# A change to a kernel

A Trainium2 kernel in raw Bass. Each change is traced through the code before it is run; then its result is given, and at the end why.

## The inputs

From the reference program:

~~~python
D_MODEL = 1024
BATCH = 1
SEQ = 512
DEPTH = 1
CTX_LEN = 256
GRID_W = 64
D_MIX = D_MODEL
D_ATTN = D_MIX // 2
D_CONV = D_MIX - D_ATTN
HEAD_DIM = 64
N_Q_HEADS = D_ATTN // HEAD_DIM
N_KV_HEADS = 2
GROUP = N_Q_HEADS // N_KV_HEADS
ROPE_AXIS_DIM = HEAD_DIM // 2
ROPE_THETA = 10000.0
Q_BLOCK = 128
CONV_WIDTH = 31
CONV_PAD = (CONV_WIDTH - 1) // 2
EPS = 1e-6
Q_LO, Q_HI = 0, D_ATTN
K_LO, K_HI = Q_HI, Q_HI + N_KV_HEADS * HEAD_DIM
V_LO, V_HI = K_HI, K_HI + N_KV_HEADS * HEAD_DIM
ZA_LO, ZA_HI = V_HI, V_HI + D_ATTN
GLU_LO, GLU_HI = ZA_HI, ZA_HI + 2 * D_CONV
ZC_LO, ZC_HI = GLU_HI, GLU_HI + D_CONV
D_IN = ZC_HI
N_MIXERS = 2
MIX_WIDTH = 3 * D_MODEL // 4
MEM_WIDTH = D_MODEL - MIX_WIDTH
MEM_HEADS = 4
MEM_HEAD_DIM = MEM_WIDTH // MEM_HEADS
MEM_TOKENS = 256
RWKV_HEADS = MIX_WIDTH // HEAD_DIM
DECAY_LORA = 64
ICLR_LORA = 64
GATE_LORA = 128
RWKV_COLS = 3 * MIX_WIDTH + DECAY_LORA + ICLR_LORA + GATE_LORA
RWKV_IN = RWKV_COLS + MEM_WIDTH
D_FF = 4 * D_MODEL
def setup_inputs(seed=0):
    out = dict(first_inputs(seed))
    for name, value in second_inputs(seed + 1).items():
        if name != "x":
            out[name + "_2"] = value
    return out
def setup_inputs(seed=0):
    import zlib
    import numpy as np
    out = dict(_drawn_inputs(seed))
    spreads = {}
    factors = {'ctx': 3.117,
     'b_mod': 2.964,
     'q_norm_w': 8.0,
     'k_norm_w': 8.0,
     'conv_b': 7.034,
     'conv_ln_w': 3.613,
     'conv_ln_b': 8.0,
     'b_pw': 5.864,
     'mem_norm_g_2': 8.0,
     'mem_q_norm_g_2': 8.0,
     'mem_k_norm_g_2': 8.0,
     'rw_w2_2': 4.837,
     'rw_a0_2': 3.578,
     'rw_k_k_2': 11.239,
     'rw_lnx_g_2': 11.696,
     'rw_lnx_b_2': 55.264,
     'norm_ffn_g_2': 3.637,
     'rw_r_k_2': 3.107}
    for name, (base, spread) in spreads.items():
        noise = np.random.default_rng([zlib.crc32(name.encode()), seed]).standard_normal(out[name].shape)
        drawn = base * np.exp(spread * noise) if base else spread * noise
        out[name] = jnp.asarray(drawn.astype(out[name].dtype))
    for name, factor in factors.items():
        out[name] = (out[name] * factor).astype(out[name].dtype)
    return out
~~~

## The kernel

This version passes the check below. Parts that the changes do not touch are left out, as marked.

~~~python
from contextlib import ExitStack
import numpy as np
import concourse.bass as bass
from concourse import mybir
F32 = mybir.dt.float32
F32R = mybir.dt.float32r
ALU = mybir.AluOpType
ACT = mybir.ActivationFunctionType
AX = mybir.AxisListType.X
P = 128
D = 1024
DK = D // P
# ... lines 13 to 15 left out
DH = 64
# ... lines 17 to 24 left out
C = 64
NC = S // C
G = 4
PARITIES = 2
HEADS = 2
LEVELS = (2, 4, 8, 16, 32)
# ... lines 31 to 135 left out
OWN_BUFFERS = 6
# ... lines 137 to 142 left out
def beside_chain(p, x):
    return f"{x}_{p + 2}" if p + 2 < NP else {"k": "qm0", "r": "qm1"}[x]
def norm_late(p):
    return 0 <= p < NP - 2
def beside_level(p, b):
    n = LEVELS.index(b)
    if p + 1 == NP:
# ... lines 150 to 156 stand in the diff
def split_beside(n):
    if n < OWN_BUFFERS + 2:
        return {1: [OWN_BUFFERS], 2: [OWN_BUFFERS + 1], 5: [OWN_BUFFERS + 2], 6: [OWN_BUFFERS + 3]}.get(n, [])
    return [n + 2] * (n + 2 < len(IN_BLOCKS))
def psum_order():
# ... lines 162 to 205 left out
    for u in range(STEPS + VALUE_LAG):
# ... lines 207 to 210 left out
        for h in range(2):
            if 0 <= t < STEPS:
                for x in range(2):
                    o.append((f"pt{t}_{h}_{x}", 1, TURN_BANKS.get((t, h), (4, 5))[x]))
# ... lines 215 to 226 left out
    def aside(*names):
        for n in names:
            o.append((n, 1, side_banks[0][side[0] % len(side_banks[0])]))
            side[0] += 1
    side_banks = [(4, 5)]
    def memory_unit(i):
        if i < MUNITS:
            aside(*(f"e{i}_{h}" for h in range(HEADS)))
        if 0 <= i - MAHEAD < MUNITS:
            aside(f"et{i - MAHEAD}")
# ... lines 237 to 239 left out
    add(*(f"{x}_0" for x in "kwAr"), "vmem", "v_0", "kks_0", "bon_0", *(f"{x}_1" for x in "wAkr"), "kks_1")
    for p in range(NP):
# ... lines 242 to 247 left out
        for n, b in enumerate(LEVELS):
# ... lines 249 to 252 left out
            ahead, behind = beside_level(p, b)
            aside(*ahead)
            if final:
# ... lines 256 to 262 stand in the diff
                memory_unit(MU_BEHIND[n])
        o.extend((f"wu_{p}_{h}", 1, h) for h in range(HEADS))
        if final:
            memory_unit(MU_SOLVE)
# ... lines 267 to 272 left out
        for n in CHAIN:
            aside(*(beside_chain(p, x) for x, lo, hi in BESIDE_CHAIN[n - 1] if lo == 0 and not final))
# ... lines 275 to 281 left out
        if p + 2 < NP:
            aside(f"kks_{p + 2}")
        elif not final:
            aside("hs9")
# ... lines 286 to 295 left out
def tiles(name):
# ... lines 297 to 299 left out
    if kind in ("xf", "mv", "wu", "h", "yh") and name.count("_") >= 1 or kind.startswith("y") and kind[1:].isdigit():
# ... lines 301 to 305 left out
    last, fulls, frees, at, plan = [None] * 8, [0] * 8, [0] * 8, 0, {}
# ... lines 307 to 310 left out
        before = []
# ... lines 312 to 317 left out
        at = here + n
    return plan
def last_product(block):
# ... lines 321 to 324 left out
    return {"k": "kc", "v": "v_lo", "pw0": "pw1",
            "pw1": "pw3"}.get(block, block)
def build(nc, small, tables, xT, ctxT, memT, weights, saved, outT):
    plan = psum_plan()
    with ExitStack() as ctx:
# ... lines 330 to 340 left out
        def sem(name):
            return ctx.enter_context(nc.semaphore(name))
# ... lines 343 to 363 left out
        psum = ctx.enter_context(nc.psum_tensor("psum", [P, 8 * S], F32))
# ... lines 365 to 377 left out
        at = 16 * S
# ... lines 379 to 395 left out
        at = 0
# ... lines 397 to 407 left out
        half = at
        TM, TAM, WU = (region(half + i * 2 * S, G, HEADS, 2 * C) for i in range(3))
        at = half + 6 * S
        XX_AT = at
        XX = region(at, 2, S); at += 2 * S
        NT, Y, TK, TV, MAK, MRK = (region(at + i * S, NC, C) for i in range(6)); at += 6 * S
# ... lines 414 to 418 left out
        XT, XN = (heads_first(XX[:, i, :].rearrange("p (n t) -> p n t", t=C)) for i in range(2))
        NT, Y, MAK, MRK = map(heads_first, (NT, Y, MAK, MRK))
        TK, TV = map(pairs_first, (TK, TV))
# ... lines 422 to 439 left out
        CATL = over("mixed_low", "work", half, P, DK, S)
# ... lines 441 to 462 left out
        assert half + DK * S <= 2 * FH_TILES * S and 2 * FH_TILES * S + 4 * D <= WORKW
# ... lines 464 to 478 left out
        def rows(half):
            return slice(half * DH, (half + 1) * DH)
# ... lines 481 to 484 left out
        def by_parity(name):
            return bank(name).rearrange("p (q n) -> p q n", q=PARITIES)
# ... lines 487 to 510 left out
        q_ready, k_ready = sem("q_ready"), sem("k_ready")
        q_high, q_low, k_high, k_low = map(sem, ("queries_high_ready", "queries_low_ready", "keys_high_ready", "keys_low_ready"))
        zeroed = sem("zeroed")
        filler_ready = sem("filler_zeroed")
        negmax, probs_scaled = sem("negmax_ready"), sem("probs_scaled")
        inverse_ready, last_gate = sem("inverse_sums_ready"), sem("last_gate_scaled")
        squares_added = sem("conv_squares_added")
        conv_out, conv_sq, conv_rs, conv_ln, conv_act = map(
            sem, ("conv_out", "conv_squares", "conv_rstd", "conv_normed", "conv_act"))
        x_pairs, x_scaled, ctx_ready = sem("x_squares_paired"), sem("x_scaled"), sem("ctx_modulated")
        ctx_scaled, ctx_summed = sem("ctx_scaled"), sem("ctx_squares_summed")
        mem_sq, mem_summed, mem_normed = sem("memory_squares"), sem("memory_squares_summed"), sem("memory_normed")
        memory_weights_in, low_rank_in = sem("memory_weights_in"), sem("low_rank_weights_in")
        x_pair_in = [sem(f"x_pair_in{j}") for j in range(DK // 2)]
# ... lines 525 to 545 left out
        def bank(name, w=None, rows=slice(0, P)):
            b, n = plan[name][:2]
            return psum[rows, b * S:b * S + (w or n * S)]
        def bank_on(name):
            return psum[:, plan[name][0] * S:8 * S]
        def is_full(name):
            return full[plan[name][0]], plan[name][2]
        def is_free(name):
            return free[plan[name][0]], plan[name][3]
# ... lines 555 to 560 left out
        def split_used(q):
            name = SPLIT[q]
            if not name.startswith("down"):
                return is_full({"k": "kx", "v": "vx"}.get(name, name))
# ... lines 565 to 569 left out
        def full_inc(ins, name):
            ins.then_inc(full[plan[name][0]], 1)
        def free_inc(ins, name):
            ins.then_inc(free[plan[name][0]], 1)
# ... lines 574 to 580 left out
        for n, (name, frees, _) in enumerate(sigmoids):
# ... lines 582 to 647 left out
        def _(pe):
            order = iter(psum_order())
            def take(name, w=None, rows=slice(0, P)):
                assert next(order)[0] == name, name
                for before in plan[name][4]:
                    pe.wait_ge(*is_free(before))
                return bank(name, w, rows)
# ... lines 655 to 658 left out
            def sum_over(name, src, n, w, each=None):
                out = take(name, w)
                for k in range(n):
                    if each:
                        pe.wait_ge(each[0], each[1] + k)
                    last = pe.matmul(out, tab("ones"), src(k), start=k == 0, stop=k == n - 1)
                full_inc(last, name)
            def project(block_name, name, src, w=S, each=None):
                wt = loaded(block_name)
                out = take(name, w)
                for k in range(DK):
                    if each:
                        pe.wait_ge(each[0], each[1] + k)
                    last = pe.matmul(out, wt[:, k * P:(k + 1) * P], src(k), start=k == 0, stop=k == DK - 1)
# ... lines 673 to 685 left out
            def in_product(block_name, name, each=None):
                full_inc(split_product(block_name, take(name), lambda k: UH[:, k, :], lambda k: UL[:, k, :],
                                       each=each), name)
            def one(name, stationary, moving, w=S):
                full_inc(pe.matmul(take(name, w), stationary, moving, start=True, stop=True), name)
# ... lines 691 to 715 left out
            outs = {}
# ... lines 717 to 921 left out
            for m in range(DK):
# ... lines 923 to 925 left out
                full_inc(split_product(f"out{m}", take(f"out{m}"), lambda k: OUTH[:, k, :], lambda k: OUTL[k][:],
                                       order=OUT_ORDER, each=gated_tile if m == 0 else None), f"out{m}")
            def memory_keys(i, lo, hi):
                if lo == 0:
                    outs[i] = take(f"kmem{i}", SM)
                for k in range(lo, hi):
                    last = pe.matmul(outs[i], MEMW[:, i, k * P:(k + 1) * P], MEM[:, k, :], start=k == 0, stop=k == DK - 1)
                if hi == DK:
                    full_inc(last, f"kmem{i}")
            def memory_values(lo, hi):
                if lo == 0:
                    outs["vmem"] = take("vmem")
                for n in range(lo, hi):
                    t, k = divmod(n, DK)
                    last = pe.matmul(outs["vmem"][:, t * SM:(t + 1) * SM], MEM[:, k, t * P:(t + 1) * P],
# ... lines 941 to 955 left out
            for x in ("wdad", "gd"):
                full_inc(split_product(x, take(x), lambda k: UHX[:, k, :], lambda k: UL[:, k, :],
                                       each=pair_tile if x == "wdad" else None), x)
                head_sums(6 if x == "wdad" else 7, SM)
            def memory_unit(i):
# ... lines 961 to 972 left out
                if 0 <= v < MUNITS:
                    j, qt = v // MTILES, v % MTILES
                    if qt == 0:
                        outs["mo"] = take(f"mo{j}")
                    pe.wait_ge(*is_free(f"et{v}"))
                    for t in range(MT):
                        for h in range(HEADS):
                            last = pe.matmul(outs["mo"][rows(h), qt * P:(qt + 1) * P],
# ... lines 981 to 985 left out
            def project_part(name, lo, hi):
                x = name[0]
                if lo == 0:
                    outs[x] = take(name)
                last = split_product(name, outs[x], lambda k: UHX[:, k, :], lambda k: UL[:, k, :], order=range(lo, hi),
# ... lines 991 to 997 left out
            def rounded_sum(name, high, low):
                out = take(name)
# ... lines 1000 to 1008 left out
            def bonus_sum(p):
                if p < 1:
                    pe.wait_ge(bonus_in, p + 1)
                    one(f"bon_{p}", tab("heads"), T2)
                else:
                    pe.wait_ge(bonus_low, p)
                    rounded_sum(f"bon_{p}", BOH, BOL)
            def gn_mean(p):
                if norm_late(p):
                    pe.wait_ge(mean_low, p + 1)
                    rounded_sum(f"gm_{p}", NORMH, MEANL)
                    return
                pe.wait_ge(*is_free(f"yh_{p}"))
                one(f"gm_{p}", tab("heads"), CAT[:, p, :])
# ... lines 1023 to 1031 left out
            def turn_pairs(name, src):
                out = take(name).rearrange("p (c n) -> p c n", c=G)
                for c in range(G):
                    last = pe.transpose(out[:, c, :], src[:, 2 * c:2 * c + 2, :], tab("ident"))
                full_inc(last, name)
            QH = [(q, h) for q in range(PARITIES) for h in range(HEADS)]
            def flipped_products(p):
                a, b = AR[p % 2][:, 0], B[p % 2]
                take(f"nf_{p}")
# ... lines 1041 to 1048 left out
            def key_products(name, p, x):
                take(name)
# ... lines 1051 to 1057 left out
            def times_inverse_both(p, b):
                names = [f"y{b}_{p}_{h}" for h in range(HEADS)]
                outs = [take(name, G * C).rearrange("p (c t) -> p c t", c=G) for name in names]
                for c in range(G):
                    for q in range(PARITIES):
                        for h in range(HEADS):
                            ins = pe.matmul(outs[h][rows(q ^ h), c, :], NT[rows(1 - q), h, c, :],
# ... lines 1065 to 1067 left out
            def times_inverse(name, h):
                out = take(name, G * C).rearrange("p (c t) -> p c t", c=G)
                for c in range(G):
                    for q in range(PARITIES):
# ... lines 1072 to 1075 left out
            def inverse_update(name, h):
                take(name)
                out = bank(name).rearrange("p (k c t) -> p k c t", k=2, t=C)
                for c in range(G):
                    for q in range(PARITIES):
                        for k in range(2):
                            if k == 0:
                                ins = pe.matmul(out[rows(q), 0, c, :], Y[rows(q), h, c, :], XT[rows(q), h, c, :],
                                                start=True, stop=True)
                            else:
                                ins = pe.matmul(out[rows(1 - q), 1, c, :], XT[rows(q), h, c, :], Y[rows(q), h, c, :],
# ... lines 1087 to 1089 left out
            def last_update(name, h):
                out = take(name, G * C).rearrange("p (c t) -> p c t", c=G)
                for c in range(G):
                    for q in range(PARITIES):
                        ins = pe.matmul(out[rows(q), c, :], Y[rows(q), h, c, :], XT[rows(q), h, c, :],
                                        start=True, stop=True)
                        if c == G - 1:
                            full_inc(ins, name)
# ... lines 1098 to 1119 stand in the diff
                for c in range(G):
                    for q, h in QH:
                        ins = pe.matmul(out[rows(h), q, c, :], WU[rows(q), c, h, 0:C], TM[rows(q), c, h, :],
                                        start=True, stop=True)
                        if c == G - 1:
                            full_inc(ins, f"gr_{p}")
            def two_terms(name, first, second):
                take(name)
# ... lines 1128 to 1143 left out
            def next_state(p, n):
                out = take(f"h_{p}_{n}", C)
# ... lines 1146 to 1161 left out
            for p in range(NP):
# ... lines 1163 to 1169 left out
                for x, src in (("ta", AR[p % 2][:, 0]), ("tb", B[p % 2]), ("tk", KD[p % 2]), ("tv", v3)):
                    if x == "tv":
                        pe.wait_ge(*is_free(f"v_{p}"))
                    turn_pairs(f"{x}_{p}", src)
                prev = None
                for b in LEVELS:
# ... lines 1176 to 1184 left out
                    if p == NP - 1:
# ... lines 1186 to 1191 left out
                        memory_unit(MU_AMID.get(LEVELS.index(b)))
# ... lines 1193 to 1209 left out
                    if p == NP - 1:
                        memory_unit(MU_BEHIND.get(LEVELS.index(b)))
                    else:
# ... lines 1213 to 1219 left out
                            bonus_sum(p + 1)
                        if b == LEVELS[-1]:
                            project_part(beside_chain(p, "k"), 0, 2)
# ... lines 1223 to 1231 stand in the diff
                else:
                    memory_unit(MU_SOLVE)
                for h in range(HEADS):
                    pe.wait_ge(*is_free(f"wu_{p}_{h}"))
# ... lines 1236 to 1240 left out
                two_terms(f"f_{p}", (lambda q, c, h: TM[rows(q), c, h, 0:C], lambda q, c, h: WU[rows(q), c, h, C:2 * C]),
                          (lambda q, c, h: TK[rows(q), c, h, :], lambda q, c, h: TV[rows(q), c, h, :]))
                pe.wait_ge(*is_free(f"ka_{p}"))
                two_terms(f"yu_{p}", (lambda q, c, h: WU[rows(q), c, h, C:2 * C], lambda q, c, h: TM[rows(q), c, h, C:2 * C]),
                          (lambda q, c, h: TV[rows(q), c, h, :], lambda q, c, h: MRK[rows(q), h, c, :]))
                for n in CHAIN:
# ... lines 1247 to 1249 left out
                    elif n > CHAIN[0]:
                        for x, lo, hi in BESIDE_CHAIN[n - 1]:
                            project_part(beside_chain(p, x), lo, hi)
# ... lines 1253 to 1258 left out
                    if n == CHAIN[1]:
                        pe.wait_ge(zeroed, 3)
                        pe.wait_ge(*is_free(f"gr_{p}"))
                        yh = take(f"yh_{p}")
# ... lines 1263 to 1276 left out
            def mixed_part(m, lo, hi):
                out = bank(f"mix{m}") if lo else take(f"mix{m}")
# ... lines 1279 to 1295 left out
            for h in range(HALVES):
                for m in range(h * FH_TILES, (h + 1) * FH_TILES):
                    full_inc(split_product(f"up{m}", take(f"up{m}"), lambda k: UH[:, k, :], lambda k: UL[:, k, :],
# ... lines 1299 to 1302 left out
                for m in range(DK):
                    out = take(f"down{h}_{m}")
# ... lines 1305 to 1314 left out
        def _(act):
# ... lines 1316 to 1320 left out
            def rms(name, out, w, scale, eps, done):
                act.wait_ge(*is_full(name))
                free_inc(act.activation(out, bank(name, w), ACT.Ln, bias=eps, scale=scale), name)
                act.wait_ge(*is_free(name))
                act.activation(out, out, ACT.Exp, scale=-0.5).then_inc(done, 1)
            def sigmoid(name, src, out=None, bias=0.0, scale=-1.0, rows=slice(0, P)):
                sigmoid_start(name, src, bias, scale, rows)
                sigmoid_end(name, out, rows)
            def sigmoid_start(name, src, bias=0.0, scale=-1.0, rows=slice(0, P)):
# ... lines 1330 to 1332 left out
                act.activation(SG[rows, n % 2, :], src, ACT.Exp, bias=bias, scale=scale).then_inc(exp_done[0], 1)
# ... lines 1334 to 1342 left out
            def head_squares(name, w=S, weight=None, rot_before=None):
# ... lines 1344 to 1346 left out
                if weight is not None:
                    if rot_before is not None:
                        act.wait_ge(*is_free(rot_before))
                    free_inc(act.activation(QW[:, 0:w], bank(name, w), ACT.Copy, scale=weight), name)
            def head_rstd(name, w=S):
                n = head_at[name]
                if n >= 2:
                    act.wait_ge(*heads[n - 2][1])
                rms(f"hs{n}", HR[:, n % 2, 0:w], w, 1.0 / DH, EPS, head_rs)
            def copy_out(name, out, w=None, src=None):
                act.wait_ge(*is_full(name))
                free_inc(act.activation(out, bank(name, w) if src is None else src, ACT.Copy), name)
            act.preload_act_table_set("natural_log_exp_and_others")
            act.wait_ge(small_in, 16)
            act.activation(SILU_E, cols("cc", 0, 2 * DK), ACT.Exp, scale=-1.0).then_inc(c_exp, 1)
            act.wait_ge(c_den, 1)
# ... lines 1363 to 1367 left out
            def weights_high(q):
# ... lines 1369 to 1382 left out
                act.activation(wsplit(q)[0], room_of(b), ACT.Copy).then_inc(w_high, 1)
            def modulated_rows(k):
# ... lines 1385 to 1388 left out
                copy_out(f"m{k}", MODROW[:, k % 2 * P:(k % 2 + 1) * P], P)
# ... lines 1390 to 1409 left out
            def first_taps(i):
# ... lines 1411 to 1415 left out
                act.activation(CTS[i % 2], GLU[:, i, 1:1 + S], ACT.Copy, scale=w[1]).then_inc(conv_begun, 1)
            for n, x in enumerate(IN_BLOCKS):
# ... lines 1418 to 1438 left out
                if x == "v":
                    copy_out("vx", RS[:, 0, :])
                    flat = VT.rearrange("p a b -> p (a b)")
                if x == "q0":
                    copy_out("v_hi", flat[:, SC:SKEYS], S)
# ... lines 1444 to 1449 left out
                if x == "q1":
                    act.wait_ge(*is_free("kc"))
                    act.activation(KH[:], KTT, ACT.Copy).then_inc(k_high, 1)
                if SPLIT_AT["q0"] + 1 < n <= SPLIT_AT["q0"] + 1 + NQ:
                    j = n - SPLIT_AT["q0"] - 2
                    act.wait_ge(q_ready, j + 1)
                    act.activation(QHI[:, j, :], QD[:, j, :], ACT.Copy).then_inc(q_high, 1)
# ... lines 1457 to 1459 left out
            def exp_scores(i, out, name, w):
                free_inc(act.activation(out, bank(name, w), ACT.Exp,
                                        bias=NEGMAX[:, i % 4:i % 4 + 1],
                                        accum_out=ROWSUM[:, i % 4:i % 4 + 1]), name)
            def exp_pair(u, h):
                i = 2 * u + h
                act.wait_ge(negmax, i + 1)
                if i >= PROBS:
                    before = i - PROBS
                    act.wait_ge(*is_full(f"pt{before // 2}_{before % 2}_1"))
                exp_scores(i, PR[i % PROBS], f"s{u}_{h}", SKEYS)
            def turned_out(t, h):
                for x in range(2):
                    copy_out(f"pt{t}_{h}_{x}", PT[:, (2 * t + h) % TURNED, x * TURN_HALF * P:(x + 1) * TURN_HALF * P],
                             TURN_HALF * P)
            act.wait_ge(q_low, NQ)
            for u in range(STEPS + TURN_LAG):
# ... lines 1477 to 1484 left out
                if u == 2:
                    copy_out("v_lo", flat[:, 0:SC], SC)
                    copy_out("gate_m", MODROW)
# ... lines 1488 to 1499 left out
            for k in OUT_ORDER:
# ... lines 1501 to 1503 left out
                act.activation(OUTH[:, k, :], CAT[:, k, :], ACT.Copy).then_inc(out_high, 1)
# ... lines 1505 to 1518 left out
            for k in range(DK):
                act.wait_ge(normed, 1 + k)
                act.activation(UHX[:, k, :], U[:, k, :], ACT.Copy).then_inc(u_high, 1)
# ... lines 1522 to 1524 left out
            def shift_start(name, n, out):
                act.wait_ge(*is_full(name))
                act.activation(out, bank(name), ACT.Copy, scale=MU1[:, n:n + 1]).then_inc(partial, 1)
# ... lines 1528 to 1537 left out
            def memory_unit(i):
# ... lines 1539 to 1546 left out
                if 0 <= i - MAHEAD < MUNITS:
                    copy_out(f"et{i - MAHEAD}", MPT[(i - MAHEAD) % 2], HEADS * SM)
            def values_out(p):
                copy_out(f"yu_{p}", CAT[:, p, :].rearrange("p (c q t) -> p q c t", c=G, q=PARITIES),
                         src=by_parity(f"yu_{p}")[:, :, 0:G * C].rearrange("p q (c t) -> p q c t", c=G))
# ... lines 1552 to 1556 left out
            def pair_inputs(p):
# ... lines 1558 to 1574 left out
                else:
                    link(act.activation(HS[:, 0, :], K0, ACT.Square, scale=col("k_k", p)))
                    act.activation(KKH[:], HS[:, 0, :], ACT.Copy).then_inc(kk_high, 1)
# ... lines 1578 to 1583 left out
            def pair_values(p):
                if p:
                    act.wait_ge(*is_full(f"tv_{p - 1}"))
                    act.wait_ge(*is_free(f"bon_{p - 1}"))
                shift_start(f"v_{p}", MU_PAIR + 3 * p + 2, V0)
            def bonus_rounded(p):
                act.wait_ge(bonus_in, p + 1)
                act.wait_ge(*is_full(f"bon_{p - 1}"))
                act.activation(BOH[:], T2, ACT.Copy).then_inc(bonus_high, 1)
            def mean_rounded(p):
# ... lines 1594 to 1596 left out
                act.activation(NORMH[:], CAT[:, p, :], ACT.Copy).then_inc(mean_high, 1)
            def gate_out(p):
# ... lines 1599 to 1601 left out
                free_inc(act.activation(GG, bank(f"gg_{p}"), ACT.Copy), f"gg_{p}")
            def gn_squares(p):
                act.wait_ge(*is_free(f"gm_{p}"))
                if norm_late(p):
                    link(act.activation(HS[:, 1, :], CAT[:, p, :], ACT.Square))
                    act.activation(NORMH[:], HS[:, 1, :], ACT.Copy).then_inc(norm_high, 1)
# ... lines 1608 to 1611 left out
            def mixed_high(k):
                act.activation(CATH[:, k, :], CAT[:, k, :], ACT.Copy).then_inc(cat_high, 1)
# ... lines 1614 to 1619 left out
            copy_out("vmem", VMEM.rearrange("p a b -> p (a b)"))
            key_norm(1)
            act.activation(HEADS_R[:], tab("heads"), ACT.Copy).then_inc(heads_rounded, 1)
            for p in range(NP):
# ... lines 1624 to 1626 left out
                    act.wait_ge(*is_full(f"yu_{p - 1}"))
                for x, out in (("ta", TAM[:, :, :, 0:C]), ("tb", TM[:, :, :, 0:C]), ("tk", TK), ("tv", TV)):
                    copy_out(f"{x}_{p}", out, src=bank(f"{x}_{p}").rearrange("p (c h t) -> p c h t", c=G, h=HEADS))
                if p and p + 1 < NP:
# ... lines 1631 to 1638 stand in the diff
                        gn_rstd(p - 1)
                    if norm_late(p - 1) and b == LEVELS[2]:
                        gate_out(p - 1)
# ... lines 1642 to 1649 stand in the diff
                            for n in range(NP - 2):
                                if norm_late(n):
                                    act.wait_ge(gated, n + 1)
# ... lines 1653 to 1655 left out
                        memory_unit(MU_BEHIND.get(LEVELS.index(b)))
                    if p + 1 < NP and b == LEVELS[1]:
                        bonus_rounded(p + 1)
                        pair_values(p + 1)
                if p + 2 < NP:
                    pair_start(p + 2)
# ... lines 1662 to 1669 stand in the diff
                    if p == NP - 1:
                        memory_unit(MU_SOLVE)
                    values_out(p)
# ... lines 1673 to 1686 left out
            for q in range(SPLIT_AT["mix0"], len(SPLIT)):
                name = SPLIT[q - 1]
                if name.startswith("mix"):
# ... lines 1690 to 1692 left out
                    act.activation(UH[:, m, :], X[:, m, :], ACT.Copy, scale=col("g_ffn", m)).then_inc(u_high, 1)
                if name.startswith("up"):
# ... lines 1695 to 1701 left out
                    act.activation(FH[:, t, :], FS[:, t, :], ACT.Copy).then_inc(h_high, 1)
# ... lines 1703 to 1705 left out
        def _(vec):
# ... lines 1707 to 1749 left out
            def modulation_columns(g, i, bias):
# ... lines 1751 to 1754 left out
                free_inc(vec.tensor_tensor(out, turned, b, ALU.add), f"{g}_t")
# ... lines 1756 to 1763 left out
            def modulated_columns(k):
# ... lines 1765 to 1767 left out
                free_inc(vec.tensor_tensor(MOD[:, 0:2, k, :], turned, b.to_broadcast([P, 2, 2]), ALU.add), f"mt{k}")
# ... lines 1769 to 1787 left out
            for half in (4, 2, 1):
                ins = vec.tensor_tensor(CTXSQ[:, 0:half, :], CTXSQ[:, 0:half, :], CTXSQ[:, half:2 * half, :], ALU.add)
                if half > 1:
# ... lines 1791 to 1794 left out
            def glu(i):
                s = sigmoid_of(f"g{i}")
                vec.wait_ge(*is_full(f"a{i}"))
                free_inc(vec.tensor_tensor(GLU[:, i, PAD:PAD + S], bank(f"a{i}"), s, ALU.mult), f"a{i}")
# ... lines 1799 to 1810 left out
            def rotary(n):
                link(vec.tensor_tensor(T1, QW[:], tab("cos"), ALU.mult))
                vec.wait_ge(*is_full(f"rot{n}"))
                free_inc(vec.tensor_tensor(T2, bank(f"rot{n}"), tab("sin"), ALU.mult), f"rot{n}")
# ... lines 1815 to 1836 left out
            for n, x in enumerate(IN_BLOCKS):
                behind = split_beside(n) if n == OWN_BUFFERS else []
                for q in split_beside(n):
                    if q not in behind:
# ... lines 1841 to 1852 left out
                if x == "k":
# ... lines 1854 to 1859 left out
                    free_inc(scaled_product(KTT[:, 0:SC], bank("kc", SC), col("kn"), HR[:, 1, 0:SC]), "kc")
# ... lines 1861 to 1872 left out
                if x[0] == "z":
                    s = sigmoid_of(x)
                    out = ZC if x[1] == "c" else ZA
                    free_inc(vec.tensor_tensor(out[:, int(x[2]), :], bank(x), s, ALU.mult), x)
                if x in ("a2", "g2"):
                    half = "ag".index(x[0]) * DK // 2
                    context_scaled(half, half + DK // 2)
                taps = convolve_on(taps, more)
                for q in behind:
                    weights_low(q)
            def divide(i):
                at = 2 * i % 4
                for h in range(HEADS):
                    vec.wait_ge(*is_free(f"e{i}_{h}"))
                link(vec.reciprocal(ROWINV[:, at:at + 2], ROWSUM[:, at:at + 2]))
                for h in range(HEADS):
# ... lines 1889 to 1894 stand in the diff
                i = 2 * u % 4
                vec.reciprocal(INVERSE[:, 2 * u:2 * u + 2], ROWSUM[:, i:i + 2]).then_inc(inverse_ready, 1)
            def times_inverse_sums(j, x):
                vec.wait_ge(*is_full(f"spread{j}"))
                ins = vec.tensor_tensor(x, bank(f"spread{j}"), x, ALU.mult)
                free_inc(ins, f"spread{j}")
                return ins
            def gated_heads(j):
                vec.wait_ge(*is_full(f"o{j}"))
                free_inc(vec.tensor_tensor(CAT[:, j, :], bank(f"o{j}"), ZA[:, j, :], ALU.mult), f"o{j}")
            def turned_out(t, h):
                for x in (1, 0):
                    vec.wait_ge(*is_full(f"pt{t}_{h}_{x}"))
                    free_inc(vec.tensor_copy(PT[:, (2 * t + h) % TURNED, x * TURN_HALF * P:(x + 1) * TURN_HALF * P],
                                             bank(f"pt{t}_{h}_{x}", TURN_HALF * P)), f"pt{t}_{h}_{x}")
            def gated_conv(n):
                vec.wait_ge(*is_full(f"pw{n}"))
                free_inc(scaled_product(CAT[:, NQ + n, :], bank(f"pw{n}"), col("b_pw", n), ZC[:, n, :], ALU.add),
                         f"pw{n}")
            vec.wait_ge(*is_free("za3"))
            for u in range(STEPS + VALUE_LAG):
# ... lines 1916 to 1922 left out
                if u == 9:
# ... lines 1924 to 1926 left out
                    free_inc(ins, "cmean")
# ... lines 1928 to 1975 left out
            for m in range(DK):
# ... lines 1977 to 1979 left out
                free_inc(scaled_sum(X[:, m, :], bank(f"out{m}"), MOD[:, 2, m, 0:1], X[:, m, :]), f"out{m}")
# ... lines 1981 to 1993 left out
            def normalise(n, row, gain, behind=None):
                vec.wait_ge(rstd, n)
                for k in range(DK + 1):
                    if k < DK:
                        scaled_product(U[:, k, :], X[:, k, :], col(gain, k), RS[:, row, :]).then_inc(normed, 1)
                    if k and behind:
                        behind(k - 1)
# ... lines 2001 to 2006 left out
            free_inc(shift_end("wdad", 1, MU_WDAD, T1), "wdad")
# ... lines 2008 to 2013 left out
            free_inc(shift_end("gd", 2, MU_GD, T2), "gd")
            weights_low(SPLIT_AT["gd"] + 2)
            denominator("gd_sig")
            for i in range(2):
                vec.wait_ge(head_rs, 7 + i)
                free_inc(scaled_product(KMEM[:, i, :], bank(f"kmem{i}", SM), col("mkn"), HR[:, i, 0:SM]), f"kmem{i}")
            def memory_queries(i):
                vec.wait_ge(head_rs, 9 + i)
                free_inc(scaled_product(QM[:, i, :], bank(f"qm{i}"), MQN8, HR[:, i, :]), f"qm{i}")
            def memory_heads(j):
                vec.wait_ge(*is_full(f"mo{j}"))
                free_inc(vec.tensor_copy(CAT[:, NP + j, :], bank(f"mo{j}")), f"mo{j}")
# ... lines 2026 to 2035 left out
            def pair_input(p, x):
                i = "krv".index(x)
                free_inc(shift_end(f"{x}_{p}", 3 + 3 * p + i, MU_PAIR + 3 * p + i, (K0, R0, V0)[i]), f"{x}_{p}")
# ... lines 2039 to 2062 left out
            def least_norm(p):
                vec.wait_ge(*is_full(f"kks_{p}"))
                free_inc(vec.tensor_scalar(HR[:, 0, :], bank(f"kks_{p}"), KK_LEAST, None, ALU.max), f"kks_{p}")
            def bonus(p):
# ... lines 2067 to 2069 left out
                vec.wait_ge(*is_full(f"bon_{p}"))
                free_inc(vec.tensor_tensor(BV[p % len(BV)], bank(f"bon_{p}"), V0, ALU.mult), f"bon_{p}")
# ... lines 2072 to 2098 left out
            def gn_centre(p):
                vec.wait_ge(*is_full(f"gm_{p}"))
                free_inc(scaled_sum(CAT[:, p, :], bank(f"gm_{p}"), -1.0 / DH, CAT[:, p, :]), f"gm_{p}")
# ... lines 2102 to 2112 left out
            def gate(p):
# ... lines 2114 to 2120 left out
                free_inc(vec.tensor_tensor(o, bank(f"gg_{p}"), o, ALU.mult), f"gg_{p}")
# ... lines 2122 to 2146 left out
            for p in range(NP):
                vec.wait_ge(*is_full(f"nf_{p}"))
                vec.tensor_tensor(NT, flipped(f"nf_{p}")[:, :, 0], mask("before", HEADS, G), ALU.mult)
                free_inc(vec.tensor_tensor(XN, flipped(f"nf_{p}")[:, :, 1], mask("m1", HEADS, G), ALU.mult), f"nf_{p}")
                vec.wait_ge(*is_full(f"na_{p}"))
                link(vec.tensor_tensor(XT, by_head(f"na_{p}")[:, :, :, 0], mask("m1t", HEADS, G), ALU.mult))
                x3 = XX.rearrange("p k (n t) -> p (k n) t", t=C)
                vec.tensor_tensor(x3, x3, mask("eye", 2 * NC), ALU.add).then_inc(x_first, 1)
                free_inc(vec.tensor_tensor(TM[:, :, :, C:2 * C].rearrange("p c h t -> p h c t"),
# ... lines 2156 to 2160 left out
                for b in LEVELS:
                    if p + 1 < NP and b == LEVELS[2]:
                        pair_input(p + 1, "v")
                    for h in range(HEADS):
# ... lines 2165 to 2169 left out
                        else:
                            for half in range(2):
                                ins = vec.tensor_tensor(Y[rows(half), h], y[rows(1 - half)], m[rows(1 - half)], ALU.mult)
                        free_inc(ins, name)
                    if p == NP - 1 and b == LEVELS[0]:
                        gn_centre(p - 1)
                    if b == LEVELS[0 if p == NP - 1 else 1]:
                        vec.wait_ge(*is_full(f"ka_{p}"))
                        vec.tensor_tensor(MAK, by_head(f"ka_{p}")[:, :, :, 0], mask("before", HEADS, G), ALU.mult)
                        free_inc(vec.tensor_tensor(MRK, by_head(f"ka_{p}")[:, :, :, 1], mask("upto", HEADS, G),
                                                   ALU.mult), f"ka_{p}")
                    if p == NP - 1:
# ... lines 2182 to 2187 stand in the diff
                            bonus_rest(p + 1)
                        if b == LEVELS[3]:
                            decayed_a(p + 1)
                        if b == LEVELS[4]:
                            decayed_b(p + 1)
                    for h in range(HEADS):
# ... lines 2194 to 2204 left out
                        free_inc(vec.tensor_tensor(old, new, old, ALU.add), name)
# ... lines 2206 to 2218 left out
                    if p == NP - 1:
                        memory_unit(MU_BEHIND.get(LEVELS.index(b)))
                    if p + 1 < NP and b == LEVELS[3]:
                        scaled_b(p + 1)
# ... lines 2223 to 2228 stand in the diff
                        gn_finish(p - 1)
                        gate(p - 1)
                    if late:
# ... lines 2232 to 2238 left out
                vec.tensor_tensor(by_pair(GT), gr[:, :, :, 0:C], mask("eye", PARITIES, G), ALU.add).then_inc(gt_ready, 1)
                vec.wait_ge(*is_full(f"f_{p}"))
                elc = ELC[p % 2].rearrange("p (c q) -> p q c", q=PARITIES)[:, :, :, None].to_broadcast([P, PARITIES, G, C])
                free_inc(vec.tensor_tensor(by_pair(FB), by_parity(f"f_{p}")[:, :, 0:G * C].rearrange(
                    "p q (c t) -> p q c t", c=G), elc, ALU.mult), f"f_{p}")
                free_inc(vec.tensor_tensor(by_pair(RP), gr[:, :, :, C:2 * C], by_pair(AR[p % 2][:, 1]),
                                           ALU.add), f"gr_{p}")
                for n in CHAIN:
# ... lines 2247 to 2250 left out
                    free_inc(scaled_sum(H[:, n + 1, :], bank(name, C), ELC[p % 2][:, n:n + 1], FB[:, n, :]), name)
# ... lines 2252 to 2274 left out
                free_inc(vec.tensor_tensor(CAT[:, p, :], bank(f"yh_{p}"), CAT[:, p, :], ALU.add), f"yh_{p}")
# ... lines 2276 to 2290 left out
            for q in range(SPLIT_AT["mix0"], len(SPLIT) + 1):
                name = SPLIT[q - 1]
                if name.startswith("mix"):
                    m = int(name[3:])
                    vec.wait_ge(*is_full(name))
                    free_inc(vec.tensor_tensor(X[:, m, :], bank(name), X[:, m, :], ALU.add), name)
# ... lines 2297 to 2303 left out
                if name.startswith("up"):
# ... lines 2305 to 2309 left out
                    free_inc(scaled_product(FS[:, t, :], bank(name), 0.0, RS[:, 1, :], ALU.max), name)
# ... lines 2311 to 2313 left out
                if name.endswith(f"_{DOWN_BLOCKS - 1}"):
# ... lines 2315 to 2317 left out
                    free_inc(vec.tensor_tensor(X[:, m, :], bank(product), X[:, m, :], ALU.add), product)
                if SPLIT_AT[f"mix{PAIR_MIX + 1}"] <= q < len(SPLIT) - 1:
                    weights_low(q + 1)
def tables_of_shapes():
# ... lines 2322 to 2324 left out
    half = DH // 2
    freq = (10000.0 ** (-(np.arange(0, half, 2, dtype=np.float32)) / np.float32(half))).astype(np.float32)
    pos = np.where((dim < half)[:, None], (tok // GRID_W)[None, :], (tok % GRID_W)[None, :]).astype(np.float32)
    ang = pos * freq[dim % (half // 2)][:, None]
# ... lines 2329 to 2331 left out
    for d in range(P):
        if d % half < half // 2:
            rot[d + half // 2, d] = -1.0
            rot[d, d + half // 2] = 1.0
# ... lines 2336 to 2354 left out
def stationary(w, rows=None):
# ... lines 2356 to 2422 left out
        at = (A_AT if name[0] == "a" else G_AT) + int(name[1]) * P
# ... lines 2424 to 2427 left out
    two = np.concatenate
# ... lines 2429 to 2434 left out
    vec = {
        "norm_w": columns(a["norm_w"][0]), "b_shift": columns(b_mod[0:D]), "b_scale": columns(b_mod[D:2 * D]),
        "b_gate": columns(b_mod[2 * D:]), "qn": columns(two([a["q_norm_w"][0]] * 2)),
        "kn": columns(two([a["k_norm_w"][0]] * 2)), "conv_b": columns(a["conv_b"][0]),
        "ln_w": columns(a["conv_ln_w"][0]), "ln_b": columns(a["conv_ln_b"][0]), "b_pw": columns(a["b_pw"][0]),
        "conv_w": conv_w.T.reshape(CK, P, TAPS).transpose(1, 0, 2).reshape(P, -1),
# ... lines 2441 to 2462 left out
~~~

## The check

Each version is built for the chip and then run in the instruction-level simulator with its race detector on. The run must end, and the outputs must be finite and agree with the reference within bounds. A version can fail by a data race, a semaphore race, a deadlock, NaN or inf, wrong values, a read of memory that it has not written, or a refusal by the build. The simulator fills memory that was never written with NaN and refuses most reads of bytes that still belong to an earlier tile. The race detector takes semaphore waits and drains, with what follows from them, as order. Queue order serves between TensorE's matmuls and transposes, except in the row-tile case below; on another engine it does not order a compute instruction's write after an earlier compute instruction's read, whatever the distance. It also counts as data races, when nothing orders them, two engines on one PSUM bank and 32-partition quadrant, reads included; two matmuls from different row tiles of one tiling mode into one bank and quadrant; and two Pool instructions in which different Q7 cores both read or both write the same 16 partitions, the cores being counted from each operand's start partition. A wait on an engine's compute instruction covers its earlier compute instructions. Most reads of SBUF or PSUM bytes last written under another tensor's name are refused, padding included.

## Change 1, to the kernel above

~~~diff
--- before.py
+++ after.py
@@ -150,7 +150,7 @@
         return {0: [f"gm_{p - 1}"], 1: [f"gv_{p - 1}"], 3: [f"gg_{p - 1}"]}.get(n, []), []
     ahead = {1: [f"v_{p + 1}"], 2: [f"gg_{p - 1}"] * (p > 0), 3: [f"gv_{p - 1}"] * (p > 0),
              4: [f"w_{p + 2}", f"A_{p + 2}"] * (p + 2 < NP)}.get(n, [])
-    behind = {0: [f"gm_{p - 1}"] * (p > 0), 2: [f"mv_{p}"], 3: [f"bon_{p + 1}"], 4: [beside_chain(p, "k")]}.get(n, [])
+    behind = {0: [f"gm_{p - 1}"] * (p > 0), 2: [f"mv_{p}_{h}" for h in range(HEADS)], 3: [f"bon_{p + 1}"], 4: [beside_chain(p, "k")]}.get(n, [])
     return ahead, behind
 QZ_BLOCKS = [f"q{j}" for j in range(NQ)] + [f"zc{i}" for i in range(CK)] + [f"za{j}" for j in range(NQ)]
 CTX_TILE = 5
@@ -256,7 +256,7 @@
                 if n in MU_AMID:
                     memory_unit(MU_AMID[n])
                 if b == LEVELS[2]:
-                    aside(f"mv_{p}")
+                    aside(*(f"mv_{p}_{h}" for h in range(HEADS)))
             o.extend(update)
             aside(*behind)
             if final and n in MU_BEHIND:
@@ -1098,22 +1098,23 @@
             def masked_values(p):
                 pe.wait_ge(*is_free(f"ka_{p}"))
                 pe.wait_ge(*is_free(f"tv_{p}"))
-                out = take(f"mv_{p}").rearrange("p (h c t) -> p h c t", h=HEADS, c=G)
-                for c in range(G):
-                    for h in range(HEADS):
-                        for q in range(PARITIES):
-                            ins = pe.matmul(out[rows(q), h, c, :], MAK[rows(q), h, c, :], TV[rows(q), c, h, :],
-                                            start=True, stop=True)
-                            if (c, h) == (G - 1, HEADS - 1):
-                                full_inc(ins, f"mv_{p}")
-            def solve(p, h):
-                out = take(f"wu_{p}_{h}").rearrange("p (c n) -> p c n", c=G)
+                outs = [take(f"mv_{p}_{h}", G * C).rearrange("p (c t) -> p c t", c=G) for h in range(HEADS)]
                 for c in range(G):
                     for q in range(PARITIES):
-                        ins = pe.matmul(out[rows(q), c, :], XT[rows(q), h, c, :], TAM[rows(q), c, h, :],
-                                        start=True, stop=True)
-                        if c == G - 1:
-                            full_inc(ins, f"wu_{p}_{h}")
+                        for h in range(HEADS):
+                            ins = pe.matmul(outs[h][rows(q ^ h), c, :], MAK[rows(q), h, c, :], TV[rows(q), c, h, :],
+                                            start=True, stop=True)
+                            if c == G - 1:
+                                full_inc(ins, f"mv_{p}_{h}")
+            def solve(p):
+                outs = [take(f"wu_{p}_{h}").rearrange("p (c n) -> p c n", c=G) for h in range(HEADS)]
+                for c in range(G):
+                    for q in range(PARITIES):
+                        for h in range(HEADS):
+                            ins = pe.matmul(outs[h][rows(q ^ h), c, :], XT[rows(q), h, c, :], TAM[rows(q), c, h, :],
+                                            start=True, stop=True)
+                            if c == G - 1:
+                                full_inc(ins, f"wu_{p}_{h}")
             def transitions(p):
                 take(f"gr_{p}")
                 out = by_parity(f"gr_{p}").rearrange("p q (c n) -> p q c n", c=G)
@@ -1223,9 +1224,9 @@
                     prev = b
                 for h in range(HEADS):
                     pe.wait_ge(*is_free(f"ta_{p}"))
-                    pe.wait_ge(*is_free(f"mv_{p}"))
+                    pe.wait_ge(*is_free(f"mv_{p}_{h}"))
                     pe.wait_ge(*is_free(f"xf_{p}_{h}"))
-                    solve(p, h)
+                solve(p)
                 if p + 1 < NP:
                     for x, lo, hi in BESIDE_CHAIN[0]:
                         project_part(beside_chain(p, x), lo, hi)
@@ -1631,8 +1632,8 @@
                     key_norm(p + 1)
                 for b in LEVELS:
                     if b == LEVELS[3] and p + 1 < NP:
-                        copy_out(f"mv_{p}", TAM[:, :, :, C:2 * C],
-                                 src=bank(f"mv_{p}").rearrange("p (h c t) -> p c h t", c=G, h=HEADS))
+                        copy_out(f"mv_{p}_0", TAM[:, :, 0, C:2 * C],
+                                 src=bank(f"mv_{p}_0", G * C).rearrange("p (c t) -> p c t", c=G))
                     if p and b == LEVELS[0]:
                         gn_squares(p - 1)
                     if p and b == LEVELS[3 if norm_late(p - 1) else 1]:
@@ -1642,8 +1643,8 @@
                     if p == NP - 1:
                         memory_unit(MU_AMID.get(LEVELS.index(b)))
                         if b == LEVELS[2]:
-                            copy_out(f"mv_{p}", TAM[:, :, :, C:2 * C],
-                                     src=bank(f"mv_{p}").rearrange("p (h c t) -> p c h t", c=G, h=HEADS))
+                            copy_out(f"mv_{p}_0", TAM[:, :, 0, C:2 * C],
+                                 src=bank(f"mv_{p}_0", G * C).rearrange("p (c t) -> p c t", c=G))
                             for m in range(PAIR_MIX):
                                 weights_high(SPLIT_AT[f"mix{m}"])
                             act.wait_ge(*is_free(f"gr_{NP - 2}"))
@@ -1662,8 +1663,7 @@
                 if p == NP - 1:
                     act.wait_ge(*is_free(f"gg_{NP - 2}"))
                     mixed_high(NP - 2)
-                for h in range(HEADS):
-                    copy_out(f"wu_{p}_{h}", WU[:, :, h, :], src=bank(f"wu_{p}_{h}").rearrange("p (c n) -> p c n", c=G))
+                copy_out(f"wu_{p}_0", WU[:, :, 0, :], src=bank(f"wu_{p}_0").rearrange("p (c n) -> p c n", c=G))
                 if p + 2 < NP:
                     pair_inputs(p + 2)
                 else:
@@ -1889,6 +1889,12 @@
                     probs = MPR[i % (MAHEAD + 1)][:, h * SM:(h + 1) * SM]
                     ins = vec.tensor_scalar(probs, probs, ROWINV[:, at + h:at + h + 1], None, ALU.mult)
                 ins.then_inc(probs_scaled, 1)
+            def second_head_values(p):
+                vec.wait_ge(*is_full(f"mv_{p}_1"))
+                mv = bank(f"mv_{p}_1", G * C).rearrange("p (c t) -> p c t", c=G)
+                for half in range(2):
+                    ins = vec.tensor_copy(TAM[rows(half), :, 1, C:2 * C], mv[rows(1 - half)])
+                free_inc(ins, f"mv_{p}_1")
             def invert_pair(u):
                 for h in range(2):
                     vec.wait_ge(*is_free(f"s{u}_{h}"))
@@ -2182,6 +2188,8 @@
                         memory_unit(MU_AMID.get(LEVELS.index(b)))
                     if late and b == LEVELS[1]:
                         changed_key(late)
+                    if b == LEVELS[3]:
+                        second_head_values(p)
                     if p + 1 < NP:
                         if b == LEVELS[2]:
                             unit_key(p + 1)
@@ -2223,6 +2231,11 @@
                         bonus(p + 1)
                 def by_pair(x):
                     return x.rearrange("p (c q) t -> p q c t", q=PARITIES)
+                vec.wait_ge(*is_full(f"wu_{p}_1"))
+                wu = bank(f"wu_{p}_1").rearrange("p (c n) -> p c n", c=G)
+                for half in range(2):
+                    ins = vec.tensor_copy(WU[rows(half), :, 1, :], wu[rows(1 - half)])
+                free_inc(ins, f"wu_{p}_1")
                 if p + 1 < NP:
                     weights_after(p + 1, "v")
                     if norm_late(p - 1):
~~~

### Trace

1. The hunks, in order.
- `beside_level`: at level index 2, `mv_{p}` becomes two side-bank names, `mv_{p}_0` and `mv_{p}_1`.
- `psum_order`: the same split for the final pair at `LEVELS[2]`.
- `masked_values`: one PSUM name per head, width `G * C` = 256, output rows `rows(q ^ h)`, `full_inc` at `c == G - 1`. `solve(p)` now takes both `wu_{p}_{h}` (banks 0 and 1) and also writes `rows(q ^ h)`.
- PE loop: waits on `is_free(f"mv_{p}_{h}")`, then one `solve(p)`.
- ACT, two places: copies only `mv_{p}_0` into `TAM[:, :, 0, C:2 * C]`.
- ACT: copies only `wu_{p}_0` into `WU[:, :, 0, :]`.
- DVE: new `second_head_values`, two copies into `TAM[rows(half), :, 1, C:2 * C]`.
- DVE: calls it at `b == LEVELS[3]`.
- DVE: two copies from `wu_{p}_1` into `WU[rows(half), :, 1, :]` after the level loop.

2. Layout. For h = 0, `q ^ h` = q, so ACT's straight copy puts parity q on `rows(q)`. For h = 1, parity 0 lands on partitions 64-127 and parity 1 on 0-63. The copy for half 0 reads `mv[rows(1)]`, which is parity 0, into `rows(0)`; half 1 reads `mv[rows(0)]`, parity 1, into `rows(1)`. The `wu` copies do the same. Shapes agree: [64, 4, 64] for mv, [64, 4, 128] for wu. Each copy has one fp32 PSUM input and an SBUF output, both starting at partition 0 or 64. The values are placed correctly.

3. Row tiles. Do matmuls of different row tiles meet in one bank and quadrant? For each c the order is (q0,h0), (q0,h1), (q1,h0), (q1,h1). Bank of h0: row tile 0 writes partitions 0-63, row tile 64 writes 64-127. Bank of h1: row tile 0 writes 64-127, row tile 64 writes 0-63. `aside` steps through `side_banks[0]`, so the two mv names get different banks (4 and 5 in some order for pairs 0 to 4); wu uses 0 and 1. Each bank and quadrant has one row tile, which closes it inside both functions. Every matmul has `start=True, stop=True`, so no sum depends on cleared bits.

4. Semaphore counts. `full_inc` fires at c = 3 for q = 0 and 1: two increments per name for mv and wu. The old mv also gave two (`(c, h) == (G - 1, HEADS - 1)` over both q). In `tiles`, the test `kind in ("xf", "mv", "wu", "h", "yh") and name.count("_") >= 1` still matches `mv_0_1`; the value returned is left out. Each name has one `free_inc`, for head 1 on the second DVE copy, and the check lets a wait on an instruction cover that engine's earlier ones. Counts per name are unchanged in form.

5. Bank parity. Each added `aside` name flips banks 4 and 5 for the side names behind it, in pairs 0 to 4. All engines resolve banks through `plan`, and `take` waits on `plan[name][4]`. How `before` is built is left out.

6. New waits, deadlock on PE and DVE, pair 0. The side sequence is `v_1` (index 1), `mv_0_0`, `mv_0_1` (behind index 2), `bon_1` (behind index 3), `w_2`, `A_2`, `k_2`. With alternation `mv_0_0` follows the bank before `v_1`, `mv_0_1` follows `v_1`, `bon_1` follows `mv_0_0`, `w_2` follows `mv_0_1`.
- `v_1` is freed by DVE `pair_input(p + 1, "v")` at the start of `LEVELS[2]`, ahead of PE's take.
- `mv_0_0` is freed by ACT at the start of `LEVELS[3]`, before PE's `bon_1`.
- `mv_0_1` is freed by DVE in `LEVELS[3]`, after the y16 products. PE issued mv behind level 8, so the wait is met, and `w_2` is taken at index 4.

For p ≥ 1, `gv_{p-1}` follows `mv_p_0` and `bon_{p+1}` follows `mv_p_1`; both frees precede them. No cycle here.

7. Final pair. The plan order at index 2 is `memory_unit(MU_AMID[2])` if present, `mv_0`, `mv_1`, the update, then `memory_unit(MU_BEHIND[2])` if present, and at index 3 `gg_{p-1}` ahead, then `memory_unit(MU_AMID[3])`. DVE frees `mv_p_1` only in `LEVELS[3]`, after y16 and after its own `memory_unit(MU_AMID.get(3))`.
- If `MU_BEHIND` has key 2, `e{i}_1` takes the bank of `mv_p_1` behind level 8. PE then waits on a DVE copy that sits after DVE's wait for y16, which PE issues later: a cycle.
- Otherwise `gg` follows `mv_p_0`, and `e{i}_0` of `MU_AMID[3]` follows `mv_p_1`. DVE's memory unit, placed before `second_head_values`, would wait for that product if it reads it: also a cycle.

`MU_AMID`, `MU_BEHIND` and DVE's `memory_unit` are left out, so this stays possible and unproven. It could be met only in the last pair.

8. Write after read on `TAM` head 1, now written by DVE. The earlier reader is PE `solve(p - 1)`. DVE waits on `is_full(f"mv_{p}_1")`, raised by later matmuls, and the Trainium skill, "PSUM — Partial Sum Buffer", states that matmuls start and complete in program order. The read in `solve(p)` follows `pe.wait_ge(*is_free(f"mv_{p}_{h}"))` for both heads. For `WU` head 1, `is_full(f"wu_{p}_1")` covers the reads of pair p − 1 by `transitions` and `two_terms`, and `pe.wait_ge(*is_free(f"wu_{p}_{h}"))` orders the new reads.

9. Waits lost with the removed ACT blocks. ACT no longer waits on `wu_{p}_1`. It now waits on `wu_{p}_0`, whose last increment is (c3, q1, h0), one matmul before the end of `solve`. The old wait covered every read of `TAM` and `XT` in the solve. The last matmul (c3, q1, h1) reads `TAM[rows(1), 3, 1, :]`. ACT's next write there is the copy of `ta_{p+1}`, behind `is_full(f"ta_{p+1}")`, a later PE product, so it is covered. ACT's wait on `mv_{p}_0` likewise stops short of the last read of `TV`; the `tv_{p+1}` copy waits on its own later `is_full`. DVE's rewrites of `XT` and `MAK` wait on `na_` and `ka_` of the next pair.

10. Moved PE waits. `solve` now waits for both heads' `xf` and `mv` frees before any matmul. Those frees come from ACT and DVE level work that does not depend on `wu`. Banks 0 and 1 are read by ACT and DVE separately, as are the two banks of mv; no two engines share a bank.

11. Weighing. No fault is certain from the printed lines. The one possible fault is the cycle of step 7, which needs a memory unit taking a side bank between the final mv and DVE's late copy. The final pair has only two side banks and places memory units amid and behind levels, so this is a real risk, but the keys are not printed. The riskiest new access is DVE's write to `TAM[rows(half), :, 1, C:2 * C]`, closed by `vec.wait_ge(*is_full(f"mv_{p}_1"))` and PE's `is_free` wait. The forecast is a pass by a narrow margin, with deadlock in the last pair as the alternative.

Verdict before the run: it passes the check (chance of passing: 52 in 100).

### Result

The version passed the check.

## Why change 1 passed

A near version failed with a data race:

~~~text
PsumBankConflict: PSUM bank conflict (core 0): PE WRITE(psum) and the earlier PE WRITE(psum) both use PSUM bank 5, partitions 64-95, and nothing orders them: the earlier instruction is PE instruction #2034 and engine PE is only synchronized with PE instructions through #2000. PSUM collision: two Tensor Engine matmuls from different row tiles (stationary operands at SBUF partitions 0 and 64, tiling mode 64x64) write the same PSUM bank quadrant (partitions 64-127 and 64-127) without ordering. The PE array runs different row tiles of one tiling mode concurrently; on trn2 this is NRT error 1004 (PSUM_COLLISION) at 4 or more fp32 columns per matmul and silently wrong sums at 1-2 columns.
[cut]
~~~

From that version to this one (the hunks that bear on the fault; 6 others are left out):

~~~diff
--- before.py
+++ after.py
@@ -151,5 +151,5 @@
     ahead = {1: [f"v_{p + 1}"], 2: [f"gg_{p - 1}"] * (p > 0), 3: [f"gv_{p - 1}"] * (p > 0),
              4: [f"w_{p + 2}", f"A_{p + 2}"] * (p + 2 < NP)}.get(n, [])
-    behind = {0: [f"gm_{p - 1}"] * (p > 0), 2: [f"mv_{p}"], 3: [f"bon_{p + 1}"], 4: [beside_chain(p, "k")]}.get(n, [])
+    behind = {0: [f"gm_{p - 1}"] * (p > 0), 2: [f"mv_{p}_{h}" for h in range(HEADS)], 3: [f"bon_{p + 1}"], 4: [beside_chain(p, "k")]}.get(n, [])
     return ahead, behind
 QZ_BLOCKS = [f"q{j}" for j in range(NQ)] + [f"zc{i}" for i in range(CK)] + [f"za{j}" for j in range(NQ)]
@@ -257,5 +257,5 @@
                     memory_unit(MU_AMID[n])
                 if b == LEVELS[2]:
-                    aside(f"mv_{p}")
+                    aside(*(f"mv_{p}_{h}" for h in range(HEADS)))
             o.extend(update)
             aside(*behind)
@@ -1100,12 +1099,12 @@
                 pe.wait_ge(*is_free(f"ka_{p}"))
                 pe.wait_ge(*is_free(f"tv_{p}"))
-                out = take(f"mv_{p}").rearrange("p (h c t) -> p h c t", h=HEADS, c=G)
+                outs = [take(f"mv_{p}_{h}", G * C).rearrange("p (c t) -> p c t", c=G) for h in range(HEADS)]
                 for c in range(G):
                     for q in range(PARITIES):
                         for h in range(HEADS):
-                            ins = pe.matmul(out[rows(q ^ h), h, c, :], MAK[rows(q), h, c, :], TV[rows(q), c, h, :],
+                            ins = pe.matmul(outs[h][rows(q ^ h), c, :], MAK[rows(q), h, c, :], TV[rows(q), c, h, :],
                                             start=True, stop=True)
-                        if c == G - 1:
-                            full_inc(ins, f"mv_{p}")
+                            if c == G - 1:
+                                full_inc(ins, f"mv_{p}_{h}")
             def solve(p):
                 outs = [take(f"wu_{p}_{h}").rearrange("p (c n) -> p c n", c=G) for h in range(HEADS)]
~~~

The easiest place to break is `masked_values`, where consecutive matmuls take stationary operands from `rows(q)`, SBUF partitions 0 or 64, and write `rows(q ^ h)`. The rule is in the message and in the Trainium skill, "PSUM — Partial Sum Buffer": different row tiles of one tiling mode may not write one bank and quadrant without synchronization.

The near version kept one bank, `take(f"mv_{p}")`, with `out[rows(q ^ h), h, c, :]`. There (q0, h1) from row tile 0 and (q1, h0) from row tile 64 both write partitions 64-127, back to back. This fits the message: bank 5, a side bank, "partitions 64-127 and 64-127", operands "at SBUF partitions 0 and 64". The message names no function and numbers only the earlier of the two matmuls, #2034; the printed hunks remove exactly such a pair.

The passing version keeps it right with `outs = [take(f"mv_{p}_{h}", G * C)... for h in range(HEADS)]`, and `aside` gives the two names different banks. In head 0's bank, row tile 0 writes 0-63 and row tile 64 writes 64-127; in head 1's bank the halves swap. Each quadrant has one row tile. The original kernel was protected by `out[rows(q), h, c, :]`. `solve` stays safe the same way, through banks 0 and 1. The chip is not run.

The trace in hindsight. Step 3 decided it: one bank per head leaves one row tile per quadrant, exactly what the near version lacked. Step 7's cycle in the final pair rested on left-out lines (`MU_AMID`, `MU_BEHIND`, DVE's `memory_unit`); the run ended, so the passing version does not have it in the simulator. Step 11's statement that the final pair has only two side banks is not shown either: `aside` reads `side_banks[0]`, and lines of `psum_order` that could reassign it are left out. Steps 4 and 5 rested on the left-out value of `tiles` and on how `before` is built; the result settles both. Step 6 placed most of PE's takes and DVE's y waits from the plan order, those lines being left out; no deadlock arose there.

To carry over. When matmuls are reordered and their output partitions are crossed against the operand partitions, as with `rows(q ^ h)`, list for each PSUM bank and quadrant which row tiles write it. More than one row tile of one tiling mode per bank and quadrant, without a semaphore wait or a drain between them, is a collision.
